# A change to a kernel

A Trainium2 kernel in raw Bass. Each change is traced through the code before it is run; then its result is given, and at the end why.

## The inputs

From the reference program:

~~~python
D_MODEL = 1024
BATCH = 1
SEQ = 512
DEPTH = 2
GRID_W = 64
N_HEADS = 16
N_KV_HEADS = 4
HEAD_DIM = D_MODEL // N_HEADS
GROUP = N_HEADS // N_KV_HEADS
Q_BLOCK = 128
ROPE_THETA = 10000.0
ATTN_QKV = N_HEADS * HEAD_DIM + 2 * N_KV_HEADS * HEAD_DIM
GLA_HEADS = 4
GLA_DK = D_MODEL // 2 // GLA_HEADS
GLA_DV = D_MODEL // GLA_HEADS
GLA_QK = GLA_HEADS * GLA_DK
GLA_V = GLA_HEADS * GLA_DV
GATE_RANK = 16
GATE_TAU = 16.0
GLA_CHUNK = 64
GLA_IN = 2 * GLA_QK + 2 * GLA_V + 2 * GATE_RANK
D_FF = 4 * D_MODEL
N_MIXERS = 2
N_ATTN = (DEPTH + 1) // 2
N_GLA = DEPTH // 2
EPS = 1e-6
DEPTH_2 = 1
CHUNK = 64
HEAD_DIM_2 = 64
A_HEADS = 4
A_LEFT_CHUNKS = 8
A_MAX_REL = 128
B_HEADS = 4
C_HEADS = 4
IDX_HEADS = 4
IDX_DIM = 64
TOPK_MAX = 256
N_BRANCH = 3
MIX_W = 256
D_FF_2 = 2816
CONV_W = 3
NEG = -1e30
N_IN = sum(COL_SIZES)
_drawn_inputs = setup_inputs
def setup_inputs(seed=0):
    out = dict(first_inputs(seed))
    for name, value in second_inputs(seed + 1).items():
        if name != "x":
            out[name + "_2"] = value
    return out
def setup_inputs(seed=0):
    import zlib
    import numpy as np
    out = dict(_drawn_inputs(seed))
    spreads = {}
    factors = {'attn_q_norm': 5.477,
     'attn_k_norm': 5.869,
     'b_ada_2': 2.711,
     'b_gate_2': 27.701,
     'rel_table_2': 4.588,
     'conv_b_2': 8.0,
     'gla_b_gate': 2.755}
    for name, (base, spread) in spreads.items():
        noise = np.random.default_rng([zlib.crc32(name.encode()), seed]).standard_normal(out[name].shape)
        drawn = base * np.exp(spread * noise) if base else spread * noise
        out[name] = __import__('jax').numpy.asarray(drawn.astype(out[name].dtype))
    for name, factor in factors.items():
        out[name] = (out[name] * factor).astype(out[name].dtype)
    return out
~~~

## The kernel

This version passes the check below. Parts that the changes do not touch are left out, as marked.

~~~python
from contextlib import ExitStack
import numpy as np
import concourse.bass as bass
import concourse.mybir as mybir
F32 = mybir.dt.float32
F32R = mybir.dt.float32r
ALU = mybir.AluOpType
ACT = mybir.ActivationFunctionType
AX = mybir.AxisListType.X
P = 128
S = 512
D = 1024
KT = D // P
TT = S // P
# ... lines 15 to 50 left out
    _at += _n
N_PRM = _at
IDENT, HALVES, ROT_A, ROT_B, CAUSAL, ADMIT = (P * i for i in range(6))
RESET = 6 * P
N_CON = RESET + S
def build(nc, xT_d, wb_d, ada_d, prm_d, con_d, rope_d, gup_d, rel_d, sel_d, out_d):
    with ExitStack() as ctx:
        def sb(name, shape, dt=F32, scope=ctx):
            return scope.enter_context(nc.sbuf_tensor(name, shape, dt))
        def sem(name):
# ... lines 61 to 67 stand in the diff
        w_hi = sb("w_hi", [P, 2, 2048], F32R)
        w_lo = sb("w_lo", [P, 2, 2048], F32R)
        with ExitStack() as scope:
            sb("con_pad0", [P, HALVES], F32, scope)
            con_r = sb("con_r", [P, 2 * P], F32R, scope)
            sb("con_pad1", [P, 3 * P], F32, scope)
            sel_r = sb("sel_r", [P, 4 * P], F32R, scope)
        con = sb("con", [P, N_CON])
        prm = sb("prm", [P, N_PRM])
        ones = sb("ones", [P, P])
        modT = sb("modT", [P, 48])
        gain2 = sb("gain2", [P, 4, KT])
        sq = sb("sq", [P, 2, 1024])
        with ExitStack() as scope:
            cum2 = sb("cum2", [P, S], F32R, scope)
        rstd = sb("rstd", [P, S])
        identr = sb("identr", [P, P], F32R)
        ps = ctx.enter_context(nc.psum_tensor("ps", [P, 8, S], F32))
        trow = sq[:].rearrange("p a (b s) -> p (a b) s", s=S)
        def pc(name, i=0, n=1):
            return prm[:, PRM[name] + i:PRM[name] + i + n]
        cact = pc("c", 0, KT)
        def mat(at):
            return con[:, at:at + P]
        def scoped(specs):
            with ExitStack() as scope:
                return {n: sb(n, s, d, scope) for n, s, d in specs}
# ... lines 95 to 108 stand in the diff
            ("m_xhi", [P, KT, S], F32R), ("m_xlo", [P, KT, S], F32R)])
        with ExitStack() as scope:
            gl = {n: sb(n, s, F32, scope) for n, s in [
                ("g_q", [P, 2, GLA_H, S]), ("g_k", [P, 2, GLA_H, S]), ("g_v", [P, TT, D]), ("g_r", [P, KT, S]),
                ("g_a", [P, 2, TT, P]), ("g_dec", [P, 2, GLA_H, NCH]), ("g_tot", [P, GLA_H, NCH]), ("g_dec2", [P, 2, GLA_H, TT])]}
            with ExitStack() as s2:
                gl.update({n: sb(n, s, F32, s2) for n, s in [
                    ("g_x", [P, GLA_H, S]), ("g_t", [P, GLA_H, S]), ("g_z", [32, S]), ("g_up", [32, 2, S])]})
            with ExitStack() as s2:
                gl.update({n: sb(n, s, F32, s2) for n, s in [
                    ("g_s", [P, 2, TT, GLA_DV]), ("g_kd", [P, 2, S]), ("g_kt", [P, 2, TT, P])]})
        with ExitStack() as scope:
            mx = {n: sb(n, s, d, scope) for n, s, d in [("x_yhi", [P, 6, S], F32R)]}
            with ExitStack() as s2:
                mx.update({n: sb(n, s, F32, s2) for n, s in [("x_pad", [P, 2, S]), ("x_braw", [P, 4, 256])]})
            mx["x_ylo"] = sb("x_ylo", [P, 6, S], F32R, scope)
# ... lines 125 to 127 left out
            mx["x_gate0"] = sb("x_gate0", [P, 3, 1024], F32, scope)
            with ExitStack() as s2:
                mx.update({n: sb(n, s, F32R, s2) for n, s in [("c_q2", [P, 4, S]), ("c_kh", [P, 1, S]), ("c_kl", [P, 1, S])]})
            mx["x_gate1"] = sb("x_gate1", [P, 3, 1024], F32, scope)
            with ExitStack() as s2:
                mx["x_mask"] = sb("x_mask", [P, 9 * P], F32, s2)
            mx["x_mask_r"] = sb("x_mask_r", [P, 9 * P], F32R, scope)
# ... lines 135 to 142 left out
            with ExitStack() as s2:
                mx.update({n: sb(n, s, d, s2) for n, s, d in [
                    ("x_mhi", [P, KT, S], F32R), ("x_mlo", [P, KT, S], F32R), ("x_m", [P, 2, 1024], F32)]})
        ff = scoped([
            ("y", [P, KT, S], F32), ("f_hi", [P, 2, 2, S], F32R), ("f_lo", [P, 2, 2, S], F32R),
            ("f_c", [P, 2, 1024], F32), ("f_r", [P, 2, 1024], F32), ("f_prm", [P, 2, 8], F32)])
        y = ff["y"]
        x_in = [sem(f"x_in{c}") for c in range(4)]
        prm_in, con_in, rope_in, rope2_in, gup_in = map(sem, ("prm_in", "con_in", "rope_in", "rope2_in", "gup_in"))
        ones_set, ident_set = sem("ones_set"), sem("ident_set")
        w_in = [sem("w_in0"), sem("w_in1")]
        hi_done, split_done = sem("hi_done"), sem("split_done")
        block_done = sem("block_done")
        n_sq, n_ssq, n_std, n_fold = sem("n_sq"), sem("n_ssq"), sem("n_std"), sem("n_folded")
        n_row, n_hi, n_app, n_gained = sem("n_row"), sem("n_hi"), sem("n_app"), sem("n_gained")
        chain = sem("dve_chain")
        achain = sem("act_chain")
        out_st = sem("out_st")
# ... lines 161 to 169 left out
        def split_hi(act, b, slot):
# ... lines 171 to 173 left out
            act.activation(w_hi[:, slot], w_raw[:, slot], ACT.Copy).then_inc(hi_done, 1)
        def _land(b, slot):
            return 16 * (b // 2 + 1) if isinstance(b, int) else (b - slot) * 8 + 16
        def split_lo(dve, b, slot):
            dve.wait_ge(hi_done, b + 1)
            dve.tensor_tensor(w_lo[:, slot], w_raw[:, slot], w_hi[:, slot].bitcast(F32), ALU.subtract).then_inc(split_done, 1)
        def quarter_hi(act, b, slot, i):
# ... lines 181 to 183 left out
            w = slice(512 * i, 512 * i + 512)
            ins = act.activation(w_hi[:, slot, w], w_raw[:, slot, w], ACT.Copy)
            if i == 3:
                ins.then_inc(hi_done, 1)
        def quarter_lo(dve, b, slot, i):
            if i == 0:
                dve.wait_ge(hi_done, b + 1)
            w = slice(512 * i, 512 * i + 512)
            ins = dve.tensor_tensor(w_lo[:, slot, w], w_raw[:, slot, w], w_hi[:, slot, w].bitcast(F32), ALU.subtract)
# ... lines 193 to 200 left out
        def three(pe, out, w, h, start, stop):
            pe.matmul(out, w[0], h[0], start=start, stop=False)
            pe.matmul(out, w[0], h[1], start=False, stop=False)
            return pe.matmul(out, w[1], h[0], start=False, stop=stop)
        def wtile(slot, at):
            return w_hi[:, slot, at:at + P], w_lo[:, slot, at:at + P]
        def pe_block(pe, b, slot, hh, pair, rows=None, ntiles=2, each=None, tiles=range(KT)):
            pe.wait_ge(split_done, b + 1)
            for k in tiles:
# ... lines 210 to 213 left out
                for n in range(ntiles):
                    last = three(pe, ps[:, 2 * pair + n, :], wtile(slot, k * 256 + n * P),
                                 (hh[0][:, k, :], hh[1][:, k, :]), k == 0, k == KT - 1)
            return last.then_inc(block_done, 1) if KT - 1 in tiles else last
        def pe_token_block(pe, b, slot, pair, width=256, count=True, after=None):
            pe.wait_ge(split_done, b + 1)
            for t in range(TT):
                out = ps[:, 2 * pair + t // 2, (t % 2) * 256:(t % 2) * 256 + width]
                for k in range(KT):
                    rows = slice(t * P, (t + 1) * P)
                    w = slice(k * 256, k * 256 + width)
                    pe.matmul(out, h_hi[:, k, rows], w_hi[:, slot, w], start=k == 0, stop=False)
                    pe.matmul(out, h_lo[:, k, rows], w_hi[:, slot, w], start=False, stop=False)
                    last = pe.matmul(out, h_hi[:, k, rows], w_lo[:, slot, w], start=False, stop=k == KT - 1)
# ... lines 228 to 230 left out
        two = lambda ap: ap.rearrange("p (a s) -> p a s", a=2)
# ... lines 232 to 234 left out
        def squares(n):
            return {5: mx["x_sq"], 7: ff["f_c"]}.get(n, sq)
# ... lines 237 to 244 left out
        n_half = sem("n_half")
        def third_square(n):
            return (ff["f_r"][:, 1] if n == 8 else ml["m_r"][:, 0]).rearrange("p (a s) -> p a s", a=2)
        def act_square(act, n, j, src):
# ... lines 249 to 268 left out
            if n == 4:
                for i in range(2):
                    ins = act.activation(to[:, i, :], src[:, 2 * j + i, :], ACT.Square, scale=G_ROOT[:, 2 * j + i:2 * j + i + 1])
            else:
                ins = act.activation(to, src[:, 2 * j:2 * j + 2, :], ACT.Square)
# ... lines 274 to 295 left out
        def dve_fold(dve, n):
            dve.wait_ge(n_sq, 4 * n + 3)
            dve.wait_ge(n_fold, 2 * FOLDED.index(n) + 1)
            dve.tensor_tensor(two(sq[:, 0]), two(sq[:, 0]), third_square(n), ALU.add).then_inc(n_fold, 1)
# ... lines 300 to 306 left out
        def act_norm_h(act, n, m, bank, shift=None):
            act_std(act, n, bank)
            for k in range(KT):
                act.wait_ge(n_row, 8 * m + k + 1)
                if shift is None:
                    act.activation(h_hi[:, k, :], trow[:, k % 4], ACT.Copy).then_inc(n_hi, 1)
                else:
                    act.activation(h_hi[:, k, :], trow[:, k % 4], ACT.Identity, bias=shift[:, k:k + 1]).then_inc(n_hi, 1)
        def dve_norm_h(dve, n, m, gain, shift=None):
            dve_rstd(dve, n)
            for k in range(KT + 1):
                if k < KT:
                    if k >= 4:
                        dve.wait_ge(n_app, 8 * n + k - 3)
                    dve.scalar_tensor_tensor(out=trow[:, k % 4], in0=x[:, k, :], scalar=gain[:, k:k + 1], in1=rstd[:],
                                             op0=ALU.mult, op1=ALU.mult).then_inc(n_row, 1)
                if k >= 1:
# ... lines 324 to 327 left out
                    if shift is None:
                        dve.tensor_tensor(h_lo[:, i, :], trow[:, i % 4], hi, ALU.subtract).then_inc(n_app, 1)
                    else:
                        dve.scalar_tensor_tensor(out=h_lo[:, i, :], in0=trow[:, i % 4], scalar=shift[:, i:i + 1], in1=hi,
                                                 op0=ALU.add, op1=ALU.subtract).then_inc(n_app, 1)
        def dve_norm_x(dve, n, gain, k):
            if k == 0:
                dve_rstd(dve, n)
            dve.scalar_tensor_tensor(out=x[:, k, :], in0=x[:, k, :], scalar=gain[:, k:k + 1], in1=X_R4[:],
                                     op0=ALU.mult, op1=ALU.mult).then_inc(n_app, 1)
        def both_gains_dve(dve):
            gf = pc("final", 0, KT)
            dve.memset(EPS2, EPS * EPS)
            dve.tensor_tensor(G_ROOT, gf, gf, ALU.mult)
            dve.tensor_tensor(G_BOTH, gf, gain2[:, 0, :], ALU.mult).then_inc(g_both, 1)
# ... lines 343 to 347 left out
        g_both = sem("g_both")
        def dve_norm_add(dve, n, gain):
            dve_rstd(dve, n)
            for k in range(KT + 1):
                if k < KT:
                    if k >= 4:
                        dve.wait_ge(n_app, 8 * n + k - 3)
                    dve.scalar_tensor_tensor(out=trow[:, k % 4], in0=y[:, k, :], scalar=gain[:, k:k + 1], in1=rstd[:],
                                             op0=ALU.mult, op1=ALU.mult).then_inc(y_row, 1)
# ... lines 357 to 360 left out
        y_row = sem("y_row")
        ynorms = {6: 0, 8: 1}
        proj_ev = sem("proj_ev")
        def mlp_hi(act, i, j):
            for k in (2 * j, 2 * j + 1):
                act.activation(ml["m_xhi"][:, k, :], x[:, k, :], ACT.Copy, scale=pc("norm_mlp", 8 * i + k)).then_inc(n_gained, 1)
        def mlp_lo(dve, i, j):
            for k in (2 * j, 2 * j + 1):
                dve.wait_ge(n_gained, 8 * i + k + 1)
                dve.scalar_tensor_tensor(out=ml["m_xlo"][:, k, :], in0=x[:, k, :], scalar=pc("norm_mlp", 8 * i + k),
                                         in1=ml["m_xhi"][:, k, :].bitcast(F32), op0=ALU.mult, op1=ALU.subtract).then_inc(n_app, 1)
        def proj_pair(i, j):
            return 3 if j == 0 else j % 2
        def pe_proj(pe, i, b0, hh, n, bank, each, tiles=range(KT)):
            for j in range(4):
# ... lines 376 to 378 left out
                pe_block(pe, b, b % 2, hh, proj_pair(i, j), each=each if j == 0 else None, tiles=tiles if j == 0 else range(KT))
# ... lines 380 to 394 left out
        def dve_proj(dve, i, b0, dst, add):
            for j in range(4):
                b = b0 + j
                dve.wait_ge(block_done, b + 1)
                d = dst[:, 2 * j:2 * j + 2, :]
                if add:
                    dve.tensor_tensor(d, d, pair_(proj_pair(i, j)), ALU.add).then_inc(proj_ev, 1)
                    dve.wait_ge(proj_ev, 4 * i + j + 1)
                    mlp_lo(dve, i, j)
                else:
                    dve.tensor_copy(d, pair_(proj_pair(i, j))).then_inc(proj_ev, 1)
# ... lines 406 to 423 stand in the diff
            return at_[name][:].rearrange("p (g r) s -> p g r s", r=2)[:, :, r, :]
        def v_heads(name, r):
            return at_[name][:].rearrange("p t (g r) n -> p t g r n", r=2)[:, :, :, r, 64 * r:64 * r + 64]
        def v_tokens(r):
            return ps[:, 2:4, :].rearrange("p a (b g r d) -> p (a b) g r d", b=2, g=2, r=2)[:, :, :, r, :]
        def attn_pe(pe):
            def aux(a):
                if a == 0:
                    pe.wait_ge(con_in, 16)
                pe.wait_ge(a_raw, a + 1)
# ... lines 434 to 440 stand in the diff
                if j >= 2:
                    pe.wait_ge(a_raw, j - 1)
                if j == V_BLOCK:
                    pe_token_block(pe, b, b % 2, (j + 1) % 2, after=lambda t: aux(j - 1) if t == 0 else None)
                elif j == 0 or j > V_BLOCK:
                    pe_block(pe, b, b % 2, HH, (j + 1) % 2, rows=0 if j == 0 else None)
                else:
                    pe_block(pe, b, b % 2, HH, (j + 1) % 2, tiles=range(2))
                    aux(j - 1)
                    pe_block(pe, b, b % 2, HH, (j + 1) % 2, tiles=range(2, KT))
            def scores(u):
                h, qt = divmod(u, TT)
                if u == 0:
                    pe.wait_ge(a_rs, LAST)
                    pe.wait_ge(a_dup, 64)
                    pe.wait_ge(a_ready, 2)
                if u == 4 * TT:
                    pe.wait_ge(a_ready, LAST)
                if u == 12 * TT:
                    pe.wait_ge(a_ready, LAST + 1)
                if u >= 4:
                    pe.wait_ge(a_exp, u - 3)
                kv = 2 * (h // 8) + h % 2
                q = at_["a_q2"][:, h, qt * P:(qt + 1) * P]
                pe.matmul(ps[:, 4 + u % 4, :], q, at_["a_kh"][:, kv, :], start=True, stop=False)
                pe.matmul(ps[:, 4 + u % 4, :], q, at_["a_kl"][:, kv, :], start=False, stop=True).then_inc(a_S, 1)
# ... lines 467 to 473 stand in the diff
                for c in range(TT):
                    w = slice(c * P, (c + 1) * P)
                    last = pe.transpose(ps[:, 2 + u % 2, w], trow[:, u % 4, w], identr[:].bitcast(F32))
                last.then_inc(a_T, 1)
            def values(u):
# ... lines 479 to 491 stand in the diff
                if s < NU:
                    scores(s)
                if s == 2:
                    aux(LAST)
                if s == NU + 3:
                    pe.wait_ge(a_exp, NU)
                    project(range(2))
                if s >= A_LAG:
                    values(s - A_LAG)
                if 0 <= s - 3 < NU:
                    turn(s - 3)
            project(range(2, KT - 1))
        def attn_act(act):
            def evacuate(a):
                j = BLOCK_OF[a]
                act.wait_ge(block_done, B_QKV + j + 1)
                if a >= 1:
# ... lines 509 to 515 stand in the diff
                if a >= 1:
                    act.wait_ge(a_rows, a)
                at = 0 if a == LAST else 4
                alink(act, act.activation(two(at_["a_rs"][:]), ps[:, at:at + 2, :], ACT.Ln, bias=pc("eps"), scale=1.0 / HD))
                act.activation(at_["a_rs"][:], at_["a_rs"][:], ACT.Exp, scale=-0.5).then_inc(a_rs, 1)
            def q_hi(a):
# ... lines 522 to 533 stand in the diff
                if j >= 1:
                    q_hi(j - 1)
                root(j)
            take_v()
            next_hi(act, B_QKV + V_BLOCK + 2, (B_QKV + V_BLOCK) % 2)
            q_hi(LAST - 1)
            def probs(u):
                act.wait_ge(a_top, u // 2 + 1)
# ... lines 542 to 547 stand in the diff
                    act.wait_ge(a_on, h - 1)
                inv = at_["a_inv"][own[h % 2]]
                act.activation(inv, ps[own[1 - h % 2], h % 2, :], ACT.Ln).then_inc(a_ln, 1)
                act.wait_ge(a_ln, h + 1)
                act.activation(inv, inv, ACT.Exp, scale=-1.0).then_inc(a_inv_s, 1)
# ... lines 553 to 571 stand in the diff
            def cosine(a):
# ... lines 573 to 590 stand in the diff
            def low(a, r):
# ... lines 592 to 598 stand in the diff
                    at = slice(2 * a - 2, 2 * a)
                    ins = dve.tensor_tensor(a_q2[own[1 - r], at, r, :], rot, a_q2[own[r], at, r, :].bitcast(F32), ALU.subtract)
                if r == 1:
# ... lines 602 to 607 stand in the diff
                if j < V_BLOCK:
                    cosine(j)
                    sine(j)
                    rotated(j)
                    rooted(j)
            def top(u):
# ... lines 614 to 638 stand in the diff
                    sine(LAST)
                if s == 10:
                    rotated(LAST)
                if s == 12:
                    rooted(LAST)
                if s in (16, 18):
                    low(LAST, s // 2 - 8)
# ... lines 646 to 652 stand in the diff
                    pool.wait_ge(a_rows, a - 1)
                for i in range(4):
                    to, of = slice(32 * i, 32 * i + 32), slice(32 * (i ^ 1), 32 * (i ^ 1) + 32)
                    pool.dma_start(at_["a_sw"][to, a % 2], at_["a_g"][of, a % 2]).then_inc(a_swap[a % 2], 16)
            swap(0)
            swap(1)
            pool.wait_ge(a_ready, 1)
            for name in ("a_kh", "a_kl"):
                for r in range(2):
                    kv = kv_heads(name, r)
# ... lines 663 to 671 stand in the diff
            if not (isinstance(u, int) and u < 2):
                pe.wait_ge(m_relu, c - 1)
            pe_block(pe, b, slot, (ml["m_xhi"], ml["m_xlo"]), par, rows=rows, each=each)
        def mlp_out(pe, i, u, par, b, slot, after=None):
            c = MLP_UNITS * i + u
            pe.wait_ge(m_lo, c + 1)
            pe.wait_ge(split_done, b + 1)
            for q in range(4):
                if not (isinstance(u, int) and u == 0 and q < 2):
                    pe.wait_ge(m_add, 4 * c + q - 1)
                for k in range(2):
                    for n in range(2):
                        last = three(pe, ps[:, 4 + 2 * (q % 2) + n, :], wtile(slot, k * 1024 + (2 * q + n) * P),
# ... lines 685 to 711 left out
        def mlp_act_in(act, i, u, par, b, slot, more=True):
# ... lines 713 to 716 left out
            r = two(ml["m_r"][:, par])
            act.activation(ml["m_hi"][:, par], r, ACT.Square)
            act.activation(r, r, ACT.Square).then_inc(m_hi, 1)
# ... lines 720 to 747 left out
        def mlp_dve_in(dve, i, u, par, b, slot, prev=True):
# ... lines 749 to 755 left out
            dve.scalar_tensor_tensor(out=two(r), in0=pair_(par), scalar=0.0, in1=rstd[:].unsqueeze(1).to_broadcast([P, 2, S]),
                                     op0=ALU.max, op1=ALU.mult).then_inc(m_relu, 1)
# ... lines 758 to 763 left out
            dve.tensor_tensor(ml["m_lo"][:, par], r.rearrange("p (a s) -> p a s", a=2), ml["m_hi"][:, par].bitcast(F32),
                              ALU.subtract).then_inc(m_lo, 1)
# ... lines 766 to 784 left out
        g_ev, g_ev2, g_log, g_xr, g_x2, g_b, g_e1, g_e2, g_qk = map(sem, (
            "g_ev", "g_ev2", "g_logits", "g_x_ready", "g_soft", "g_cum", "g_exp", "g_expn", "g_qk"))
        g_aT, g_ac, g_qi, g_am, g_kd, g_kT, g_kc, g_ckv, g_st, g_O, g_sq, g_ss, g_rt, g_oh, g_ol, g_row = map(sem, (
            "g_aT", "g_a_copied", "g_q_inter", "g_a_masked", "g_kd_s", "g_kT", "g_kt_s", "g_ckv", "g_states", "g_O", "g_sq",
            "g_ss", "g_root", "g_o_hi", "g_o_lo", "g_row"))
        g_or = sem("g_o_rooted")
# ... lines 791 to 876 left out
        def gla_act(act, b0):
# ... lines 878 to 895 left out
            def turned(h):
                for d in range(2):
# ... lines 898 to 900 left out
                    act.activation(gl["g_kt"][:, d], ps[:, half_of(h) + 2 * d + 1, :].rearrange("p (t k) -> p t k", t=TT), ACT.Copy).then_inc(g_kc, 1)
            for j in range(N_GLA):
                b = b0 + j
                act.wait_ge(block_done, b + 1)
                if j == 0:
                    act.activation(gl["g_z"][:], ps[0:32, 0, :], ACT.Copy).then_inc(g_ev, 1)
                elif j < 5:
                    t, i = ("g_q", 2 * (j - 1)) if j < 3 else ("g_k", 2 * (j - 3))
                    act.activation(gl[t][:, 0, i:i + 2, :], pair_(j % 2), ACT.Copy, scale=GLA_DK ** -0.5 if j < 3 else 1.0).then_inc(g_ev, 1)
                elif j < 9:
                    c = 256 * (j - 5)
                    act.activation(gl["g_v"][:, :, c:c + 256], pair_(j % 2).rearrange("p a (b n) -> p (a b) n", n=256), ACT.Copy).then_inc(g_ev, 1)
# ... lines 913 to 927 left out
            for h in range(GLA_H):
# ... lines 929 to 933 left out
                act.activation(two(sq[:, 0]), ps[:, half_of(h):half_of(h) + 2, :], ACT.Square).then_inc(g_sq, 1)
# ... lines 935 to 941 left out
                for i in range(2):
                    act.wait_ge(g_row, 2 * h + i + 1)
                    act.activation(h_hi[:, 2 * h + i, :], gl["g_r"][:, 2 * h + i, :], ACT.Copy).then_inc(g_oh, 1)
        def gla_dve(dve, b0):
            def cumulate(d):
# ... lines 947 to 959 left out
                dve.tensor_tensor(first, first, half_totals(0), ALU.subtract if d == 0 else ALU.add).then_inc(g_b, 1)
            def scaled(d):
# ... lines 962 to 965 left out
                dve.tensor_tensor(qk("g_k", d), gl["g_k"][:, 0], gl["g_t"][:], ALU.mult).then_inc(g_qk, 1)
            def decayed(h):
                for d in range(2):
                    if h >= 1:
                        dve.wait_ge(g_kT, 2 * h)
                    dve.tensor_tensor(by_tile(gl["g_kd"][:, d]), by_tile(qk("g_k", d)[:, h, :]), half_decay(d, h, 1 - d), ALU.mult).then_inc(g_kd, 1)
            def queries(h):
                for d in range(2):
                    dve.wait_ge(g_aT, 2 * h + d + 1)
                    q = by_tile(qk("g_q", d)[:, h, :])
                    dve.tensor_tensor(q, q, half_decay(d, h, d), ALU.mult).then_inc(g_qi, 1)
# ... lines 977 to 1025 left out
            def gated(h):
                dve.wait_ge(g_or, h + 1)
                for i in range(2):
                    r = gl["g_r"][:, 2 * h + i, :]
                    dve.tensor_tensor(r, r, sq[:, 1, i * S:(i + 1) * S], ALU.mult).then_inc(g_row, 1)
                for i in range(2):
# ... lines 1032 to 1034 left out
                    dve.tensor_tensor(h_lo[:, f, :], gl["g_r"][:, f, :], h_hi[:, f, :].bitcast(F32), ALU.subtract).then_inc(g_ol, 1)
# ... lines 1036 to 1056 left out
        ada_in, ada_row, ada_used, ada_sum, mod_set = [sem("ada_in0"), sem("ada_in1")], sem("ada_row"), sem("ada_used"), sem("ada_sum"), sem("mod_set")
        c_set, ada_acc_s = sem("c_set"), sem("ada_acc_s")
        def ada_pool(pool, half):
# ... lines 1060 to 1065 left out
            for j in range(j0, j0 + HALF_ADA):
                pool.wait_ge(ada_in[j % 2], 16 * (j // 2 + 1))
                for k in range(KT):
# ... lines 1069 to 1072 left out
                    pool.tensor_scalar(ml["ada_t"][:, k % 2], w, cact[:, k:k + 1], None, ALU.mult).then_inc(ada_row, 1)
# ... lines 1074 to 1083 left out
        def ada_pe(pe, half):
            pe.wait_ge(ada_acc_s, KT * HALF_ADA * (half + 1))
# ... lines 1086 to 1088 left out
        def ada_dve(dve, half):
            dve.wait_ge(ada_sum, half + 1)
# ... lines 1091 to 1096 left out
            dve.wait_ge(mod_set, half + 1)
        x_raw, x_aux, x_rot, x_tok, x_wi = map(sem, ("x_raw", "x_aux", "x_rot_s", "x_tokens", "x_weights"))
        i_S, i_relu, i_acc, f_raw, f_soft, f_row, bias_in, sel_in = map(sem, (
            "i_scores", "i_relu", "i_acc", "f_raw", "f_soft", "f_row", "bias_in", "sel_in"))
        x_consts, x_bset, x_bhi, x_bias, x_cosd = map(sem, ("x_constants", "x_bias_set", "x_bias_hi", "x_bias_lo", "x_cos_done"))
        c_hi, c_lo, m_set = map(sem, ("c_hi", "c_lo", "mask_set"))
        x_khi, x_klo, x_qhi, x_qlo, x_v, x_ones, x_dup = map(sem, (
            "x_k_hi", "x_k_lo", "x_q_hi", "x_q_lo", "x_values", "x_ones", "x_dup"))
        X_S, X_top, X_exp, X_T, X_pt, X_PV, X_ln, X_inv, X_on, X_oh, X_ol = map(sem, (
            "x_scores", "x_max", "x_exp", "x_turned", "x_p_turned", "x_pv", "x_ln", "x_inv", "x_o_norm", "x_o_hi", "x_o_lo"))
        t_raw, t_sig, t_use, t_sum, t_hi, t_lo, t_br = map(sem, (
            "t_raw", "t_gate", "t_used", "t_merged", "t_hi", "t_lo", "t_branch"))
        SCORES = [(qt, h) for qt in range(1, TT) for h in range(4)]
# ... lines 1110 to 1140 left out
        def mix_pe(pe, b0):
# ... lines 1142 to 1161 left out
            def index_score(i):
                qt, h = SCORES[i]
# ... lines 1164 to 1203 left out
            def scores(u):
                f, hh, qt = u // 16, u // TT % 4, u % TT
# ... lines 1206 to 1244 left out
            def values(u):
                g, qt = u // TT, u % TT
# ... lines 1247 to 1293 left out
        def mix_act(act, b0):
            def tokens(pair, n0, n1):
                return pair_(pair).rearrange("p a (b n) -> p (a b) n", n=256)[:, :, n0:n1]
            def raw(a, j, pair):
# ... lines 1298 to 1300 left out
                act.activation(two(mx["x_g"][:]), pair_(pair), ACT.Copy).then_inc(x_raw, 1)
            def keys(i, pair, r):
                act.activation(by_parity("b_k2", r)[own[r]], pair_(pair)[own[r]], ACT.Copy).then_inc(x_khi, 1)
            def queries(i, pair, r):
                act.activation(by_parity("b_q2", r)[own[r]], pair_(pair)[own[r]], ACT.Copy, scale=HD ** -0.5).then_inc(x_qhi, 1)
            def values_of(pair):
                act.wait_ge(x_ones, 2)
                src = tokens(pair, 0, 256).rearrange("p t (g r d) -> p t g r d", g=2, r=2)
                dst = mx["b_v"][:].rearrange("p t (g r) n -> p t g r n", r=2)
                for r in range(2):
                    act.activation(dst[:, :, :, r, 64 * r:64 * r + 64], src[:, :, :, r, :], ACT.Copy).then_inc(x_v, 1)
# ... lines 1312 to 1315 left out
            act.activation(mx["c_kh"][:], two(mx["x_rot"][:])[:, 0:1, :], ACT.Copy).then_inc(c_hi, 1)
            act.wait_ge(block_done, b0 + 3)
            act.activation(F_LOG, ps[0:4, 6, :], ACT.Identity, bias=pc("b_forget")[0:4]).then_inc(f_raw, 1)
            act.activation(C_WI, tokens(0, 132, 136), ACT.Copy, scale=0.5).then_inc(x_wi, 1)
# ... lines 1320 to 1338 left out
            act.activation(BIAS_HI, BIAS_RAW, ACT.Copy).then_inc(x_bhi, 1)
# ... lines 1340 to 1348 left out
            for r in range(2):
                act.activation(by_parity("c_q2", r)[own[r]], two(mx["x_rot"][own[r]]), ACT.Copy, scale=HD ** -0.5).then_inc(c_hi, 1)
# ... lines 1351 to 1359 left out
            def turned(u):
# ... lines 1361 to 1364 left out
                act.activation(x_pt[:, u % 2, 0:n], ps[:, 3, 0:n], ACT.Copy).then_inc(X_pt, 1)
            def inverse(g):
                pair, r = g // 2, g % 2
                act.wait_ge(X_PV, TT * (g + 1))
                if pair >= 2:
                    act.wait_ge(X_ol, pair - 1)
                inv = mx["x_o"][own[r], pair % 2, :]
                act.activation(inv, ps[own[1 - r], 6 + r, :], ACT.Ln).then_inc(X_ln, 1)
                act.wait_ge(X_ln, g + 1)
                act.activation(inv, inv, ACT.Exp, scale=-1.0).then_inc(X_inv, 1)
            def out_hi(pair):
                act.wait_ge(X_on, 2 * pair + 2)
                act.activation(mx["x_yhi"][:, y_tile(pair), :], mx["x_o"][:, pair % 2, :], ACT.Copy).then_inc(X_oh, 1)
# ... lines 1378 to 1417 left out
        def mix_dve(dve, b0):
            def rope(a):
# ... lines 1420 to 1432 left out
                rot, g = two(mx["x_rot"][:]), two(mx["x_g"][:])
                if a == 0:
                    dve.tensor_tensor(rot[:, 0, :], rot[:, 0, :], g[:, 0, :], ALU.add)
                    dve.tensor_tensor(mx["x_ki"][:, 0, :], rot[:, 1, :], g[:, 1, :], ALU.add).then_inc(x_rot, 1)
# ... lines 1437 to 1439 left out
                elif a == 1:
                    dve.tensor_tensor(mx["x_qi"][:], rot, g, ALU.add).then_inc(x_rot, 1)
                else:
                    dve.tensor_tensor(rot, rot, g, ALU.add).then_inc(x_rot, 1)
            def c_queries_lo():
                dve.wait_ge(x_rot, 3)
                for r in range(2):
                    dve.wait_ge(c_hi, r + 2)
                    dve.scalar_tensor_tensor(out=by_parity("c_q2", r)[own[1 - r]], in0=two(mx["x_rot"][own[r]]), scalar=HD ** -0.5,
                                             in1=by_parity("c_q2", r)[own[r]].bitcast(F32), op0=ALU.mult, op1=ALU.subtract).then_inc(c_lo, 1)
# ... lines 1450 to 1462 left out
            def forget():
# ... lines 1464 to 1470 left out
                dve.tensor_tensor(CUM2[32:36], CUM, CUM2[0:4].bitcast(F32), ALU.subtract).then_inc(f_row, 1)
            def index_scores():
                dve.wait_ge(x_wi, 1)
                for i, (qt, h) in enumerate(SCORES):
# ... lines 1475 to 1478 left out
                    if h == 0:
                        dve.tensor_scalar(sc, trow[:, i % 3, 0:n], w, None, ALU.mult).then_inc(i_acc, 1)
                    else:
                        dve.scalar_tensor_tensor(out=sc, in0=trow[:, i % 3, 0:n], scalar=w, in1=sc, op0=ALU.mult, op1=ALU.add).then_inc(i_acc, 1)
# ... lines 1483 to 1485 left out
            def top_k(r0, r1):
                for r in range(r0, r1):
                    at = [0, 0]
                    for i, qt in enumerate(TURNS[r]):
                        dve.max(X_M8[:, 8 * i:8 * i + 8], mask_of(qt)).then_inc(chain, 1)
                        links["d"] += 1
                        at[i] = links["d"]
                    for i, qt in enumerate(TURNS[r]):
                        dve.wait_ge(chain, at[i])
                        dve.match_replace(mask_of(qt), X_M8[:, 8 * i:8 * i + 8], mask_of(qt), TAKEN).then_inc(chain, 1)
                        links["d"] += 1
                    dve.wait_ge(chain, links["d"])
                    for qt in TURNS[r]:
                        if sum(turn.count(qt) for turn in TURNS[:r + 1]) == TOPK // 8:
                            dve.tensor_scalar(mask_r(qt), mask_of(qt), TAKEN, NEG, ALU.not_equal, ALU.mult).then_inc(m_set, 1)
            def keys_lo(i, pair, r):
                dve.wait_ge(x_khi, 2 * i + r + 1)
                dve.tensor_tensor(by_parity("b_kl", r)[own[r]], pair_(pair)[own[r]], by_parity("b_k2", r)[own[r]].bitcast(F32), ALU.subtract).then_inc(x_klo, 1)
            def queries_lo(i, pair, r):
                dve.wait_ge(x_qhi, 2 * i + r + 1)
                dve.scalar_tensor_tensor(out=by_parity("b_q2", r)[own[1 - r]], in0=pair_(pair)[own[r]], scalar=HD ** -0.5,
                                         in1=by_parity("b_q2", r)[own[r]].bitcast(F32), op0=ALU.mult, op1=ALU.subtract).then_inc(x_qlo, 1)
# ... lines 1508 to 1528 left out
            def normed(g):
                pair, r = g // 2, g % 2
                dve.wait_ge(X_inv, g + 1)
                o = mx["x_o"][own[r], pair % 2, :]
                dve.tensor_tensor(o, ps[own[r], 6 + r, :], o, ALU.mult).then_inc(X_on, 1)
# ... lines 1534 to 1548 left out
        def mix_pool(pool, b0):
            def low(b):
# ... lines 1551 to 1553 left out
                pool.tensor_tensor(w_lo[:, s_], w_raw[:, s_], w_hi[:, s_].bitcast(F32), ALU.subtract).then_inc(split_done, 1)
            def twice(i):
                for name, ready in (("b_k2", x_khi), ("b_kl", x_klo)):
                    for r in range(2):
                        pool.wait_ge(ready, 2 * i + r + 1)
                        k = by_parity(name, r)
                        pool.dma_start(k[own[1 - r]], k[own[r]]).then_inc(x_dup, 16)
            def out_lo(pair):
                pool.wait_ge(X_oh, pair + 1)
                t = y_tile(pair)
                pool.tensor_tensor(mx["x_ylo"][:, t, :], mx["x_o"][:, pair % 2, :], mx["x_yhi"][:, t, :].bitcast(F32), ALU.subtract).then_inc(X_ol, 1)
# ... lines 1565 to 1573 left out
            pool.tensor_tensor(BIAS_LO, BIAS_RAW, BIAS_HI.bitcast(F32), ALU.subtract).then_inc(x_bias, 1)
# ... lines 1575 to 1629 left out
        def merge_act(act, b0):
# ... lines 1631 to 1642 left out
            def merged(p):
                act.wait_ge(t_sum, p + 1)
                act.activation(mx["x_mhi"][:, 2 * p:2 * p + 2, :], two(mx["x_m"][:, p % 2]), ACT.Copy).then_inc(t_hi, 1)
# ... lines 1646 to 1665 left out
        def merge_dve(dve, b0):
            def merge(p):
                m = mx["x_m"][:, p % 2]
                for br in range(3):
# ... lines 1670 to 1679 left out
                    dve.tensor_tensor(two(out), two(g), pair_(BRANCH_PAIR[p][br]), ALU.mult).then_inc(t_use, 1)
# ... lines 1681 to 1686 left out
            def low(p):
                dve.wait_ge(t_sum, p + 1)
                dve.wait_ge(t_hi, p + 1)
                dve.tensor_tensor(mx["x_mlo"][:, 2 * p:2 * p + 2, :], two(mx["x_m"][:, p % 2]), mx["x_mhi"][:, 2 * p:2 * p + 2, :].bitcast(F32),
                                  ALU.subtract).then_inc(t_lo, 1)
# ... lines 1692 to 1711 left out
        f_pr, f_ce, f_t1, f_conv, f_ge, f_gm, f_hs, f_ls, f_out, f_add, y_zero = map(sem, (
# ... lines 1713 to 1718 left out
        def ffn_down(pe, u, b, slot, after=None):
# ... lines 1720 to 1750 left out
        def ffn_act(act, b0, n):
            def unit(u, b, d, first=False, last=False):
# ... lines 1753 to 1767 left out
                act.activation(ff["f_hi"][:, p_], two(ff["f_r"][:, p_]), ACT.Copy).then_inc(f_hs, 1)
# ... lines 1769 to 1781 left out
        def ffn_dve(dve, b0):
            def params(u, d):
                at = PRM["conv"]
                src = prm[:, at + 8 * u:at + 8 * u + 8] if isinstance(u, int) else prm[:, bass.ds(u * 8 + at, 8)]
                dve.tensor_scalar(ff["f_prm"][:, d % 2, :], src, 1.0, None, ALU.mult).then_inc(f_pr, 1)
# ... lines 1787 to 1795 left out
            def unit(u, b, d, first=False, last=False):
# ... lines 1797 to 1814 left out
                dve.tensor_tensor(two(ff["f_r"][:, p_]), two(ff["f_c"][:, p_]), pair_(1), ALU.mult).then_inc(f_gm, 1)
# ... lines 1816 to 1822 left out
                dve.tensor_tensor(ff["f_lo"][:, p_], two(ff["f_r"][:, p_]), ff["f_hi"][:, p_].bitcast(F32), ALU.subtract).then_inc(f_ls, 1)
# ... lines 1824 to 1853 left out
def program(nc, block, e):
# ... lines 1855 to 1858 left out
    def _(sp):
# ... lines 1860 to 1866 left out
        sp.dma_start(e["at_"]["a_cos"][:], e["rope_d"][0]).then_inc(e["rope_in"], 16)
        sp.dma_start(e["at_"]["a_sin"][:], e["rope_d"][1]).then_inc(e["rope_in"], 16)
# ... lines 1869 to 1947 left out
    def _(dve):
# ... lines 1949 to 1954 left out
        dve.tensor_copy(e["identr"][:], e["mat"](IDENT)).then_inc(e["ident_set"], 1)
# ... lines 1956 to 1977 left out
    def _(pe):
# ... lines 1979 to 1981 left out
        e["pe_proj"](pe, 0, B_WO0, e["a_out"], 1, 6, lambda k: pe.wait_ge(e["a_ol"], k + 1), tiles=(KT - 1,))
# ... lines 1983 to 2061 left out
    for at, half in ((ROT_A, 16), (ROT_B, 32)):
# ... lines 2063 to 2108 left out
~~~

## The check

Each version is built for the chip and then run in the instruction-level simulator with its race detector on. The run must end, and the outputs must be finite and agree with the reference within bounds. A version can fail by a data race, a semaphore race, a deadlock, NaN or inf, wrong values, a read of memory that it has not written, or a refusal by the build. The simulator fills memory that was never written with NaN and refuses most reads of bytes that still belong to an earlier tile. The race detector takes semaphore waits and drains, with what follows from them, as order. Queue order serves between TensorE's matmuls and transposes, except in the row-tile case below; on another engine it does not order a compute instruction's write after an earlier compute instruction's read, whatever the distance. It also counts as data races, when nothing orders them, two engines on one PSUM bank and 32-partition quadrant, reads included; two matmuls from different row tiles of one tiling mode into one bank and quadrant; and two Pool instructions in which different Q7 cores both read or both write the same 16 partitions, the cores being counted from each operand's start partition. A wait on an engine's compute instruction covers its earlier compute instructions. Most reads of SBUF or PSUM bytes last written under another tensor's name are refused, padding included.

## Change 1, to the kernel above

~~~diff
--- before.py
+++ after.py
@@ -61,7 +61,8 @@
             return ctx.enter_context(nc.semaphore(name))
         x = sb("x", [P, KT, S])
         with ExitStack() as scope:
-            p_turned = sb("p_turned", [P, KT, S], F32, scope)
+            p_hi = sb("p_hi", [P, KT, S], F32R, scope)
+            p_lo = sb("p_lo", [P, KT, S], F32R, scope)
         h_hi = sb("h_hi", [P, KT, S], F32R)
         h_lo = sb("h_lo", [P, KT, S], F32R)
         w_raw = sb("w_raw", [P, 2, 2048])
@@ -95,14 +96,14 @@
         with ExitStack() as scope:
             at_ = {n: sb(n, s, d, scope) for n, s, d in [
                 ("a_q2", [P, 16, S], F32R), ("a_kh", [P, 4, S], F32R), ("a_kl", [P, 4, S], F32R),
-                ("a_v", [P, TT, 4, P], F32), ("a_nmax", [P, 64], F32)]}
+                ("a_vh", [P, TT, 4, P], F32R), ("a_vl", [P, TT, 4, P], F32R), ("a_nmax", [P, 64], F32), ("a_inv", [P, S], F32)]}
             with ExitStack() as s2:
                 at_.update({n: sb(n, s, F32, s2) for n, s in [
-                    ("a_sq", [P, 1024]), ("a_g", [P, 2, 1024]), ("a_sw", [P, 2, 1024]), ("a_rot", [P, 2, 1024]), ("a_rs", [P, 1024]),
+                    ("a_g", [P, 2, 1024]), ("a_sw", [P, 2, 1024]), ("a_rot", [P, 1024]), ("a_rs", [P, 1024]),
                     ("a_cos", [P, S]), ("a_sin", [P, S])]})
             with ExitStack() as s2:
                 at_.update({n: sb(n, s, F32, s2) for n, s in [
-                    ("a_pad0", [P, 2, 1024]), ("a_o", [P, 2, S]), ("a_pad1", [P, 1024]), ("a_inv", [P, S])]})
+                    ("a_pad0", [P, 1024]), ("a_o", [P, 2, S]), ("a_pad1", [P, 1024]), ("a_p", [P, 2, S])]})
         ml = scoped([
             ("m_hi", [P, 2, 2, S], F32R), ("m_lo", [P, 2, 2, S], F32R), ("m_r", [P, 2, 1024], F32),
             ("ada_w", [P, 2, 2048], F32), ("ada_t", [P, 2, 256], F32), ("ada_acc", [P, HALF_ADA, 256], F32),
@@ -406,18 +407,21 @@
                 if j < 3:
                     next_lo(dve, b + 2, b % 2)
         a_raw, a_aux, a_rs, a_rows, a_qhi, a_ready, a_vset, a_v_in, a_dup = map(sem, (
-            "a_raw", "a_aux", "a_rs_s", "a_rows", "a_qhi", "a_ready", "a_vset", "a_v_in", "a_dup"))
+            "a_raw", "a_aux", "a_rs_s", "a_rows", "a_qhi", "a_ready", "a_vset", "a_v_hi", "a_dup"))
+        a_v_lo, a_th, a_tl = map(sem, ("a_v_lo", "a_p_hi", "a_p_lo"))
         a_swap = (sem("a_swapped0"), sem("a_swapped1"))
         a_S, a_top, a_exp, a_T, a_pt, a_PV, a_ln, a_inv_s, a_on, a_oh, a_ol = map(sem, (
             "a_scores", "a_max", "a_exp", "a_turned", "a_p_turned", "a_pv", "a_ln", "a_inv_s", "a_o_norm", "a_o_hi", "a_o_lo"))
         V_BLOCK, LAST = 4, 4
+        def squared(a):
+            return at_["a_sw"][:, 1] if a == LAST else sq[:, 0]
         BLOCK_OF = (0, 1, 2, 3, 5)
         twice_row = lambda row: row.unsqueeze(1).to_broadcast([P, 2, S])
         NU = 4 * 16
         a_q2 = at_["a_q2"][:].rearrange("p (t r) s -> p t r s", r=2)
         a_out = (a_q2[:, :, 0, :], a_q2[:, :, 1, :])
         own = (slice(0, 64), slice(64, P))
-        A_LAG = 8
+        A_LAG = 10
         def a_pair(j):
             return pair_((j + 1) % 2)
         def kv_heads(name, r):
@@ -434,7 +438,7 @@
                 if a >= 1:
                     pe.wait_ge(a_rs, a)
                 for i in range(2):
-                    last = pe.matmul(ps[:, (0 if a == LAST else 4) + i, :], mat(HALVES), at_["a_sq"][:, i * S:(i + 1) * S], start=True, stop=True)
+                    last = pe.matmul(ps[:, (0 if a == LAST else 4) + i, :], mat(HALVES), squared(a)[:, i * S:(i + 1) * S], start=True, stop=True)
                 last.then_inc(a_aux, 1)
             for j in range(N_QKV):
                 b = B_QKV + j
@@ -467,7 +471,7 @@
             def turn(u):
                 if u == 0:
                     pe.wait_ge(ident_set, 1)
-                    pe.wait_ge(a_v_in, 2)
+                    pe.wait_ge(a_v_lo, 2)
                 pe.wait_ge(a_exp, u + 1)
                 if u >= 2:
                     pe.wait_ge(a_pt, u - 1)
@@ -479,13 +483,15 @@
                 h, c = divmod(u, TT)
                 if u == 0:
                     pe.wait_ge(a_rs, LAST + 1)
+                    pe.wait_ge(a_v_lo, 2)
                 if c == 0:
-                    pe.wait_ge(a_pt, TT * h + TT)
+                    pe.wait_ge(a_tl, TT * h + TT)
                     if h >= 2:
                         pe.wait_ge(a_on, h - 1)
                 kv = 2 * (h // 8) + h % 2
                 half = slice(TT * (h % 2), TT * (h % 2) + TT)
-                pe.matmul(ps[:, h % 2, :], at_["a_v"][:, c, kv, :], p_turned[:, half, :][:, c, :], start=c == 0, stop=c == TT - 1).then_inc(a_PV, 1)
+                three(pe, ps[:, h % 2, :], (at_["a_vh"][:, c, kv, :], at_["a_vl"][:, c, kv, :]),
+                      (p_hi[:, half, :][:, c, :], p_lo[:, half, :][:, c, :]), c == 0, c == TT - 1).then_inc(a_PV, 1)
             def project(tiles):
                 pe_block(pe, B_WO0, B_WO0 % 2, a_out, proj_pair(0, 0), each=lambda k: pe.wait_ge(a_ol, k + 1), tiles=tiles)
             for s in range(NU + A_LAG):
@@ -509,7 +515,7 @@
                     act.wait_ge(a_aux, a)
                 if a >= 2:
                     act.wait_ge(a_rows, a - 1)
-                act.activation(two(at_["a_sq"][:]), a_pair(j), ACT.Square)
+                act.activation(two(squared(a)), a_pair(j), ACT.Square)
                 act.activation(two(at_["a_g"][:, a % 2]), a_pair(j), ACT.Copy, scale=pc("kg" if a == 0 else "qg")).then_inc(a_raw, 1)
             def root(a):
                 act.wait_ge(a_aux, a + 1)
@@ -522,12 +528,12 @@
                 act.wait_ge(a_rows, a + 1)
                 for r in range(2):
                     dst = kv_heads("a_kh", r)[own[r]] if a == 0 else a_q2[own[r], 2 * a - 2:2 * a, r, :]
-                    act.activation(dst, two(at_["a_rot"][own[r], a % 2]), ACT.Copy).then_inc(a_qhi, 1)
+                    act.activation(dst, two(at_["a_rot"][own[r]]), ACT.Copy).then_inc(a_qhi, 1)
             def take_v():
                 act.wait_ge(block_done, B_QKV + V_BLOCK + 1)
-                act.wait_ge(a_vset, 1)
+                act.wait_ge(a_vset, 2)
                 for r in range(2):
-                    act.activation(v_heads("a_v", r), v_tokens(r), ACT.Copy).then_inc(a_v_in, 1)
+                    act.activation(v_heads("a_vh", r), v_tokens(r), ACT.Copy).then_inc(a_v_in, 1)
             for j in range(V_BLOCK):
                 evacuate(j)
                 next_hi(act, B_QKV + j + 2, (B_QKV + j) % 2)
@@ -542,6 +548,13 @@
                 if u >= 4:
                     act.wait_ge(a_T, u - 3)
                 act.activation(trow[:, u % 4], ps[:, 4 + u % 4, :], ACT.Exp, bias=at_["a_nmax"][:, u:u + 1]).then_inc(a_exp, 1)
+            def rounded(u):
+                h, qt = divmod(u, TT)
+                act.wait_ge(a_pt, u + 1)
+                if qt == 0 and h >= 2:
+                    act.wait_ge(a_PV, TT * (h - 1))
+                half = slice(TT * (h % 2), TT * (h % 2) + TT)
+                act.activation(p_hi[:, half, qt * P:(qt + 1) * P], at_["a_p"][:, u % 2, :].rearrange("p (c q) -> p c q", q=P), ACT.Copy).then_inc(a_th, 1)
             def inverse(h):
                 act.wait_ge(a_PV, TT * (h + 1))
                 if h >= 2:
@@ -553,19 +566,21 @@
             def out_hi(t):
                 act.wait_ge(a_on, 2 * t + 2)
                 act.activation(a_q2[:, t, 0, :], at_["a_o"][:, t % 2, :], ACT.Copy).then_inc(a_oh, 1)
-            for s in range(NU + 11):
+            for s in range(NU + 13):
                 if 0 <= s - 2 < NU:
                     probs(s - 2)
+                if 0 <= s - 5 < NU:
+                    rounded(s - 5)
                 if s == 0:
                     evacuate(LAST)
                 if s == 4:
                     root(LAST)
                 if s == 14:
                     q_hi(LAST)
-                if s >= 12 and s % TT == 0:
-                    inverse((s - 12) // TT)
-                if s >= 18 and s % 8 == 2:
-                    out_hi((s - 18) // 8)
+                if s >= 14 and s % TT == 2:
+                    inverse((s - 14) // TT)
+                if s >= 20 and s % 8 == 4:
+                    out_hi((s - 20) // 8)
                 if 6 <= s < 10:
                     quarter_hi(act, B_WO0 + 1, (B_WO0 + 1) % 2, s - 6)
         def attn_dve(dve):
@@ -573,18 +588,18 @@
                 dve.wait_ge(a_raw, a + 1)
                 if a == 0:
                     dve.wait_ge(rope_in, 32)
-                if a >= 2:
-                    dve.wait_ge(a_qhi, 2 * a - 2)
-                dve.tensor_tensor(two(at_["a_rot"][:, a % 2]), two(at_["a_g"][:, a % 2]), twice_row(at_["a_cos"][:]), ALU.mult)
+                if a >= 1:
+                    dve.wait_ge(a_ready, a)
+                dve.tensor_tensor(two(at_["a_rot"][:]), two(at_["a_g"][:, a % 2]), twice_row(at_["a_cos"][:]), ALU.mult)
             def sine(a):
                 dve.wait_ge(a_swap[a % 2], 64 * (a // 2 + 1))
                 sw = two(at_["a_sw"][:, a % 2])
                 link(dve, dve.tensor_tensor(sw, sw, twice_row(at_["a_sin"][:]), ALU.mult))
             def rotated(a):
-                rot = at_["a_rot"][:, a % 2]
+                rot = at_["a_rot"][:]
                 link(dve, dve.tensor_tensor(rot, rot, at_["a_sw"][:, a % 2], ALU.add))
             def rooted(a):
-                rot = at_["a_rot"][:, a % 2]
+                rot = at_["a_rot"][:]
                 dve.wait_ge(a_rs, a + 1)
                 dve.scalar_tensor_tensor(out=rot, in0=rot, scalar=1.0 if a == 0 else HD ** -0.5,
                                          in1=at_["a_rs"][:], op0=ALU.mult, op1=ALU.mult).then_inc(a_rows, 1)
@@ -592,7 +607,7 @@
                 if r == 0:
                     dve.wait_ge(a_rows, a + 1)
                 dve.wait_ge(a_qhi, 2 * a + r + 1)
-                rot = two(at_["a_rot"][own[r], a % 2])
+                rot = two(at_["a_rot"][own[r]])
                 if a == 0:
                     ins = dve.tensor_tensor(kv_heads("a_kl", r)[own[r]], rot, kv_heads("a_kh", r)[own[r]].bitcast(F32), ALU.subtract)
                 else:
@@ -602,6 +617,11 @@
                     ins.then_inc(a_ready, 1)
             for j in range(V_BLOCK + 1):
                 next_lo(dve, B_QKV + j + 2, (B_QKV + j) % 2)
+                if j == V_BLOCK:
+                    dve.wait_ge(a_vset, 2)
+                    for r in range(2):
+                        dve.wait_ge(a_v_in, r + 1)
+                        dve.tensor_tensor(v_heads("a_vl", r), v_tokens(r), v_heads("a_vh", r).bitcast(F32), ALU.subtract).then_inc(a_v_lo, 1)
                 if j >= 1:
                     for r in range(2):
                         low(j - 1, r)
@@ -614,25 +634,23 @@
                 dve.wait_ge(a_S, u + 2)
                 dve.tensor_reduce(at_["a_nmax"][:, u:u + 2], ps[:, 4 + u % 4:6 + u % 4, :], AX, ALU.max, negate=True).then_inc(a_top, 1)
             def turned(u):
-                h, qt = divmod(u, TT)
                 dve.wait_ge(a_T, u + 1)
-                if qt == 0 and h >= 2:
-                    dve.wait_ge(a_PV, TT * (h - 1))
-                half = slice(TT * (h % 2), TT * (h % 2) + TT)
-                dve.tensor_copy(p_turned[:, half, qt * P:(qt + 1) * P], ps[:, 2 + u % 2, :].rearrange("p (c q) -> p c q", q=P)).then_inc(a_pt, 1)
+                if u >= 2:
+                    dve.wait_ge(a_tl, u - 1)
+                dve.tensor_copy(at_["a_p"][:, u % 2, :], ps[:, 2 + u % 2, :]).then_inc(a_pt, 1)
             def normed(h):
                 t, r = divmod(h, 2)
                 dve.wait_ge(a_inv_s, h + 1)
                 if t >= 2:
                     dve.wait_ge(a_ol, t - 1)
                 dve.tensor_tensor(at_["a_o"][own[r], t % 2, :], ps[own[r], r, :], at_["a_inv"][own[r]], ALU.mult).then_inc(a_on, 1)
-            for s in range(NU + 10):
+            for s in range(NU + 12):
                 if s >= 2 and s % 2 == 0 and s - 2 < NU:
                     top(s - 2)
                 if 0 <= s - 4 < NU:
                     turned(s - 4)
-                if s >= 13 and s % TT == 1:
-                    normed((s - 13) // TT)
+                if s >= 15 and s % TT == 3:
+                    normed((s - 15) // TT)
                 if s == 6:
                     cosine(LAST)
                 if s == 8:
@@ -646,7 +664,8 @@
                 if 20 <= s < 24:
                     quarter_lo(dve, B_WO0 + 1, (B_WO0 + 1) % 2, s - 20)
         def attn_pool(pool):
-            pool.memset(at_["a_v"][:], 1.0).then_inc(a_vset, 1)
+            for r in range(2):
+                pool.memset(at_["a_vh" if r == 0 else "a_vl"][:].bitcast(F32), 1.0 - r).then_inc(a_vset, 1)
             def swap(a):
                 pool.wait_ge(a_raw, a + 1)
                 if a >= 2:
@@ -663,9 +682,21 @@
                     pool.dma_start(kv[own[1 - r]], kv[own[r]]).then_inc(a_dup, 16)
             for a in range(2, LAST + 1):
                 swap(a)
-            for t in range(KT):
+            def lower(u):
+                h, qt = divmod(u, TT)
+                pool.wait_ge(a_th, u + 1)
+                half = slice(TT * (h % 2), TT * (h % 2) + TT)
+                w = slice(qt * P, (qt + 1) * P)
+                pool.tensor_tensor(p_lo[:, half, w], at_["a_p"][:, u % 2, :].rearrange("p (c q) -> p c q", q=P),
+                                   p_hi[:, half, w].bitcast(F32), ALU.subtract).then_inc(a_tl, 1)
+            def out_low(t):
                 pool.wait_ge(a_oh, t + 1)
                 pool.tensor_tensor(a_q2[:, t, 1, :], at_["a_o"][:, t % 2, :], a_q2[:, t, 0, :].bitcast(F32), ALU.subtract).then_inc(a_ol, 1)
+            for s in range(NU + 14):
+                if 0 <= s - 6 < NU:
+                    lower(s - 6)
+                if s >= 21 and s % 8 == 5:
+                    out_low((s - 21) // 8)
         m_relu, m_hi, m_lo, m_out, m_add = map(sem, ("m_relu", "m_hi_s", "m_lo_s", "m_out", "m_add"))
         def mlp_in(pe, i, u, par, b, slot, rows=None, each=None):
             c = MLP_UNITS * i + u
~~~

### Trace

1. The hunks in order.
- Allocation: `p_turned` becomes `p_hi`, `p_lo` (F32R, 16 KiB each) in a scope that closes before `h_hi`, `h_lo`.
- `at_`: `a_v` becomes F32R `a_vh`, `a_vl`; `a_inv` moves to the outer scope; `a_sq` goes; `a_rot` has one slot; the second `s2` is `a_pad0`, `a_o`, `a_pad1`, `a_p`.
- New semaphores `a_v_lo`, `a_th`, `a_tl`; `squared(a)` is `sq[:, 0]`, or `a_sw[:, 1]` for LAST; `A_LAG` is 10.
- PE: `aux` reads `squared(a)`; `turn(0)` and `values(0)` wait on `a_v_lo`; `values` uses `three` and waits on `a_tl`.
- ACT: Square into `squared(a)`; `take_v` writes `a_vh`; new `rounded`; loop offsets shift by 2.
- DVE: `cosine` waits on `a_ready`; new `a_vl` subtraction from banks 2 and 3; `turned` writes `a_p`.
- Pool: two memsets through `.bitcast(F32)`; new `lower`; `out_low` interleaved.

2. Aliases in `s2`, in KiB per partition. First scope: `a_g` 0-8, `a_sw` 8-16 (slot 0 at 8-12, slot 1 at 12-16), `a_rot` 16-20, `a_rs` 20-24, `a_cos` 24-26, `a_sin` 26-28. Second scope: `a_pad0` 0-4, `a_o` 4-8, `a_pad1` 8-12, `a_p` 12-16. So `a_o` lies on `a_g` slot 1 and `a_p` lies on `a_sw[:, 1]`, which is `squared(LAST)`. The `at_` total goes from 32+16+8+0.25+36 to 32+16+16+0.25+2+28, a growth of 2 KiB.

3. Does `a_p` overwrite the LAST squares before they are read? ACT writes them in `evacuate(LAST)` at its s=0. PE reads them in `aux(LAST)` at s=2, after `pe.wait_ge(a_raw, 5)`; that increment sits on the Copy following the Square and covers it. The first write of `a_p` is DVE `turned(0)`, after `dve.wait_ge(a_T, 1)`. `a_T` comes from the transposes of `turn(0)` at PE s=3, issued behind `aux(LAST)`, and a wait on an engine's compute instruction covers its earlier compute instructions. The read is therefore complete before `a_p` is written.

4. Is slot 1 of `a_sw` free when the Square lands? Its last earlier reader is DVE `rotated(3)`. `evacuate(4)` waits `a_rows >= 3` only, but `q_hi(LAST - 1)` runs earlier on ACT with `act.wait_ge(a_rows, 4)`, raised by `rooted(3)` after `rotated(3)`. `swap(4)` writes slot 0 and `swap(3)` finished before `sine(3)`. Ordered.

5. `sq[:, 0]` as the square buffer for a=0..3 is `trow[:, 0:2]`. Its last earlier readers are the `h_lo` subtractions of `dve_norm_h`, which PE needs before `block_done` of the first block; the wait inside `pe_block` is left out. Between trips `act.wait_ge(a_aux, a)` orders each Square after the previous `aux`. `probs(0)` rewrites `trow[:, 0]` after `root(3)` waited `a_aux >= 4`.

6. Single `a_rot`. `cosine(a)` waits `a_ready >= a`, raised by `low(a-1, 1)`, which itself waited `a_qhi >= 2(a-1)+2`, so both ACT reads of `q_hi(a-1)` are done. On DVE `low(j-1)` precedes `cosine(j)`; on ACT `q_hi(j-1)` needs only `a_rows >= j`. `cosine(4)` at s=6 needs `a_ready >= 4` from `low(3, 1)`, already issued. No cycle arises.

7. Banks 2 and 3 hold the V tokens (j=4, pair 1). ACT `take_v` reads them twice (r=0, r=1), each over all 128 partitions of `ps[:, 2:4, :]`, incrementing `a_v_in` to 1 and 2. The new DVE loop reads:
`dve.wait_ge(a_v_in, r + 1)` then `tensor_tensor(v_heads("a_vl", r), v_tokens(r), ...)`.
For r=0 DVE waits for `a_v_in >= 1` only. Its read of `v_tokens(0)` touches banks 2 and 3 in every quadrant, and ACT's second Copy reads `v_tokens(1)` from the same banks and quadrants. Does anything order the two? Before this loop DVE runs `next_lo(dve, B_QKV + 6, ...)`, whose body is left out; the printed `split_lo` waits `hi_done >= b + 1`. ACT issues `next_hi(act, B_QKV + V_BLOCK + 2, ...)`, block `B_QKV + 6`, directly after `take_v()`. If `next_lo` carries the `split_lo` wait, DVE reaches the V loop only after an ACT instruction later than both Copies has completed, which covers them. The name pairing and the equal block number point that way. The suspicion closes on that wait, resting on an unprinted wrapper. PE's later write of bank 2 in `turn(0)` waits `a_v_lo >= 2`.

8. The `a_p` ring. `turned(u)` waits `a_tl >= u-1`, that is `lower(u-2)`, which waited `a_th >= u-1`, so `rounded(u-2)` has also read the slot. u=2 waits for 1, u=63 for 62. `rounded(u)` waits `a_pt >= u+1`; `lower(u)` inherits it. `values` at c=0 waits `a_tl >= 4h+4`; h=15 needs 64, the final count. Overwrite of half h%2 waits `a_PV >= 4(h-1)`; h=2 needs 4, all of head 0. `p_lo` follows through `a_th`.

9. Aliasing of `p_hi`, `p_lo` on `h_hi`, `h_lo`: the last PE reader is block j=5, issued before `turn(0)`; `rounded(0)` follows `a_T >= 1` through `a_pt`. Each half is fully written under its own name (four qt columns, four c rows) before `values` reads it.

10. Deadlock test. `rounded(8)` at ACT s=13 needs `a_PV >= 4`, from `values(3)` at PE s=13. Before it PE issues `scores(13)`, needing `a_exp >= 10`, `probs(9)` at ACT s=11, and `values(0)` needed `a_tl >= 4`, from `rounded(3)` at ACT s=8. `inverse(0)` at ACT s=14, `normed(0)` at DVE s=15; `values(8)` at PE s=18 needs `a_on >= 1`. DVE s=15 first runs `turned(11)`, needing `turn(11)` at PE s=14 and `lower(9)`, from ACT s=14. `out_low(0)` at Pool s=21 needs `out_hi(0)` at ACT s=20, needing `normed(1)` at DVE s=19, after `turned(15)` and `lower(13)` at Pool s=19. Last trips: `inverse(15)` at 74, `normed(15)` at 75 in `range(76)`, `out_hi(7)` at 76 in `range(77)`, `out_low(7)` at 77 in `range(78)`. All dependencies point backwards. Pool's `swap(4)` precedes `lower` and needs only ACT s=0.

11. Operand legality. `a_vh` and `a_vl` are F32R tensors read by the matmuls in `three`. Every other F32R matmul operand printed here is written through its F32R view by ACT, DVE or Pool, and `.bitcast(F32)` appears only on reads; `identr` is even produced by a `tensor_copy` into the F32R tensor. The new line writes through the cast: `pool.memset(at_["a_vh" ...][:].bitcast(F32), 1.0 - r)`. The ones columns, half of each `[P, 128]` stationary operand, are never rewritten, so an F32R matmul consumes bytes whose producer has a plain F32 output. The DMA page treats a float32r destination as a cast, so the format is distinct from float32 on the write side. Whether the build rejects an unrounded producer of an F32R operand the Trainium skill does not say. The values 1.0 and 0.0 are numerically right: the row sums come out as ones·(hi+lo). The line that sets the ones of `b_v` in the mixer is left out. Pool `lower` touches SBUF only, each core on its own partitions.

12. Weighing. The ordering checks of steps 3 to 10 close, step 7 only through the unprinted `next_lo`. The one operand that departs from the kernel's discipline is the F32-typed memset into F32R matmul weights; a refusal there would come at build time on every schedule, ahead of the possible bank race of step 7. The forecast is a build refusal, with a pass as the next likeliest result.

Verdict before the run: the build refuses it (chance of passing: 36 in 100).

### Result

The version passed the check. It also gave the right result on a Trainium2 chip.

## Why change 1 passed

A near version failed with a data race:

~~~text
RaceCondition: Single-core race (core 0)
WRITE(a_rot) without proper synchronization with prior op READ(a_rot) which is DVE instruction #26, but this WRITE is only synchronized with DVE instructions through #24.
Prior Instruction I-3441 : DVE TensorTensor wait:S[a_qhi]>=1 out=[dt.float32r@a_kl_set:[[2048, 64], [1024, 2], [1, 512]]] in=[dt.float32@a_rot_set:[[1024, 64], [1, 1024]], dt.float32@a_kh_set:[[2048, 64], [1024, 2], [1, 512]]] op=AluOpType.subtract 
[cut]
~~~

From that version to this one:

~~~diff
--- before.py
+++ after.py
@@ -589,6 +589,6 @@
                 if a == 0:
                     dve.wait_ge(rope_in, 32)
-                if a >= 2:
-                    dve.wait_ge(a_qhi, 2 * a - 2)
+                if a >= 1:
+                    dve.wait_ge(a_ready, a)
                 dve.tensor_tensor(two(at_["a_rot"][:]), two(at_["a_g"][:, a % 2]), twice_row(at_["a_cos"][:]), ALU.mult)
             def sine(a):
~~~

The weakest place is `a_rot`, which the change cuts from two slots to one. In DVE's loop `low(j - 1, r)` reads `a_rot`, and `cosine(j)` overwrites it next on the same queue. By the check's stated rule, queue order on a compute engine other than TensorE does not order a write after an earlier read. The line that keeps it right is `dve.wait_ge(a_ready, a)` for `a >= 1`: `low(a - 1, 1)` raises `a_ready`, and a wait on an engine's compute instruction covers its earlier compute instructions, so `low(a - 1, 0)` is complete too. ACT's reads in `q_hi(a - 1)` are covered, since `low(a - 1, 1)` waited for `a_qhi >= 2a`.

The near version kept the two-slot guard, `if a >= 2: dve.wait_ge(a_qhi, 2 * a - 2)`, so `cosine(1)` had no such wait. The message names the read, I-3441, with `wait:S[a_qhi]>=1` and output `a_kl`: that is `low(0, 0)`, DVE instruction #26. The message is cut before naming the write, which is synchronized only through #24; in the printed loop the first write of `a_rot` after `low(0, 0)` is `cosine(1)`.

The memset through `.bitcast(F32)` into `a_vh` and `a_vl` was accepted by the build, and the chip result was right. The near version on a chip: not run.

The trace in hindsight. Step 11 went wrong and step 12 built the forecast on it: "a refusal there would come at build time on every schedule". The step admitted that "the Trainium skill does not say", yet ranked the refusal above a pass. It assumed that a `memset` through `.bitcast(F32)` would be refused as the producer of an F32R matmul operand. The cited rule on a float32r destination concerns DMA casts, not `memset`. The claim "Every other F32R matmul operand printed here is written through its F32R view" was set against partial code: `con_r` and `sel_r` are F32R tensors in a closed scope, with writers left out, so no uniform discipline was shown. With steps 3 to 10 closed, steps 5 and 7 through waits that are left out, the trace's own checks supported a pass.

The bank race raised in step 7 did not appear in the passing run.

To carry over. When a raw Bass buffer drops from two slots to one, check that each overwrite is ordered after the last reader of the previous trip by a semaphore wait or a drain, or by what follows from them, readers on the same engine and the first reuse included. A build refusal should be forecast only from a stated rule for that instruction, not from a break in the kernel's habits.
